# A change to a kernel

A Trainium2 kernel in Tile. Each change is traced through the code before it is run; then its result is given, and at the end why.

## The inputs

From the reference program:

~~~python
D_MODEL = 1024
BATCH = 1
SEQ = 1024
DEPTH = 1
D_MIX = D_MODEL
POOL_WINDOWS = (2, 4, 8, 16)
POOL_GROUPS = len(POOL_WINDOWS)
POOL_CH = 64
POOL_WIDTH = POOL_GROUPS * POOL_CH
MAX_WIN = max(POOL_WINDOWS)
HGRN_WIDTH = D_MIX - POOL_WIDTH
HGRN_HEAD_DIM = 128
HGRN_HEADS = HGRN_WIDTH // HGRN_HEAD_DIM
CHUNK = 64
D_FF = 4 * D_MODEL
RMS_EPS = 1e-5
IN_WIDTH = POOL_WIDTH + 4 * HGRN_WIDTH
GRID_W = 64
NA_HEADS = 8
NA_HEAD_DIM = 64
D_ATTN = NA_HEADS * NA_HEAD_DIM
NA_KH = 8
NA_KW = 16
Q_BLOCK_W = 16
K_BLOCK_W = 2 * NA_KW
N_COL_BLOCKS = GRID_W // Q_BLOCK_W
CONV_CH = 512
CONV_K = 31
D_FF_2 = 2816
FFN_CONV_K = 3
D_IN = 3 * D_ATTN + 2 * CONV_CH + 2 * D_MODEL
EPS = 1e-6
NEG = -1e30
_drawn_inputs = setup_inputs
def setup_inputs(seed=0):
    out = dict(first_inputs(seed))
    for name, value in second_inputs(seed + 1).items():
        if name != "x":
            out[name + "_2"] = value
    return out
def setup_inputs(seed=0):
    import zlib
    import numpy as np
    out = dict(_drawn_inputs(seed))
    spreads = {}
    factors = {'b_in_2': 7.935,
     'rpb_2': 7.892,
     'conv_dw_b_2': 8.0,
     'conv_ln_b_2': 21.567,
     'ffn_dw_b_2': 7.827,
     'conv_ln_g_2': 2.672}
    for name, (base, spread) in spreads.items():
        noise = np.random.default_rng([zlib.crc32(name.encode()), seed]).standard_normal(out[name].shape)
        drawn = base * np.exp(spread * noise) if base else spread * noise
        out[name] = __import__('jax').numpy.asarray(drawn.astype(out[name].dtype))
    for name, factor in factors.items():
        out[name] = (out[name] * factor).astype(out[name].dtype)
    return out
~~~

## The kernel

This version passes the check below. Parts that the changes do not touch are left out, as marked.

~~~python
from contextlib import ExitStack, contextmanager
import numpy as np
import concourse.bass as bass
import concourse.tile as tile
from concourse import mybir
F32 = mybir.dt.float32
F32R = mybir.dt.float32r
BF16 = mybir.dt.bfloat16
U8 = mybir.dt.uint8
AF = mybir.ActivationFunctionType
ALU = mybir.AluOpType
AX = mybir.AxisListType
P = 128
T = 1024
HN = 512
D = 1024
EPS1 = 1e-5
EPS2 = 1e-6
POOL_W = (2, 4, 8, 16)
LEVELS = (64, 32, 16, 8, 4, 2)
VECS = [
    ("g_mix", 8), ("lb", 6), ("g_hgrn", 6), ("pool_s", 2), ("g_mlp", 8), ("g_fin", 8),
# ... lines 23 to 26 left out
VOFF = {}
# ... lines 28 to 31 left out
NV = _o
HP_EVAC, HP_PREP, CONV_LATE = 300, 400, 1000
CH = ((0, 512), (512, 768), (768, 1024))
FB = dict(f=3, q=3, g=3)
ORDER = ("f0+q0 p0 v0 f1 g0 a00 c00 b00 a01 c01 b01 q1 a10 c10 g1 b10 a11 c11 f2 b11 v1 q2 g2 a20 c20 b20 f3 a21 c21 b21 q3 g3 "
         "a30 c30 b30 v2 a31 c31 f4 q4 g4 b31 a40 c40 b40 f5 q5 a41 c41 g5 b41 a50 c50 b50 a51 c51 p1 b51")
SQ = 1
KS = (2, 3, 4, 5, 0, 1, 6, 7)
CN = (5, 6, 8, 9)
OUTS = (((0, 1), (2, 3), (4, 5), (6, 7)), ((0, 1, 2, 3), (4, 5, 6, 7)), ((0, 1), (2, 3), (4, 5), (6, 7)))
ORD = (0, 1, 1, 1, 2, 2, 2, 2)
WA = 3
EA = "vvvvvvgg"
MA = (2, 2)
PA = (2, 2, 1)
SKEW = 2
SB = 4
FILL = (("cb0", "ca0", "q1", "k1"), ("cb1", "ca1", "q2", "k2"), ("cb2", "ca2", "q3", "k3"), ("cb3", "ca3"))
PG = (4, 6, 3, 3)
PAIRED = (0, 4, 1, 5, 2, 6, 3, 7)
LEAD, TRAIL = 2, 2
LEAD2 = 2
class Body:
    def __init__(self, ctx, tc, A):
        self.ctx, self.tc, self.nc, self.A = ctx, tc, tc.nc, A
        self.n = 0
        self.build()
    def nm(self, s="t"):
        self.n += 1
        return f"{s}_{self.n}"
    def pool(self, name, **kw):
        kw.setdefault("bufs", 1)
        if kw.get("space") != bass.MemoryType.DRAM:
            kw.setdefault("reuse_waits", "tile")
        return self.tc.tile_pool(name=name, **kw)
    def half(self, pool, tag, bufs=None, dt=F32):
        return pool.tile([P, HN], dt, tag=tag, name=self.nm(tag), **({} if bufs is None else dict(bufs=bufs)))
    def vec(self, name, i=0, n=1):
        return self.vecs[:, VOFF[name] + i:VOFF[name] + i + n]
    @contextmanager
    def psum(self, g, m=None, tag="m"):
        self.pmt = tag
        self.pmb = m or 8 - g
        with self.pool("pg", bufs=g, space=bass.MemoryType.PSUM) as self.pg, \
                self.pool("pm", bufs=8 - g, space=bass.MemoryType.PSUM) as self.pm:
            yield
    def eng(self, i):
        return self.nc.vector if EA[i] == "v" else self.nc.gpsimd
    def w_seq(self, seq):
        self.seq, self.wpos, self.wready = seq, 0, []
    def w_prep(self):
        nc = self.nc
        i = self.wpos + len(self.wready)
        with self.tc.high_priority(offset=HP_PREP):
            self.w_prep_(i)
    def w_prep_(self, i):
        nc = self.nc
        key, src = self.seq[i]
        if key[0] == "st":
            return self.st_prep(key, *src)
        raw = self.wp.tile([P, D], F32, tag="wraw", name=self.nm("wraw"), bufs=2)
        if key == ("p", 0):
            hi, lo = (self.xp.tile([P, D], F32R, tag=n, name=self.nm(n)) for n in ("whx", "wlx"))
        elif key[:2] == ("dn2", 5):
            hi, lo = self.big(self.H0, F32R, "whi"), self.big(self.H0, F32R, "wlo")
        else:
            hi = self.wp.tile([P, D], F32R, tag="whi", name=self.nm("whi"), bufs=2)
            lo = self.wp.tile([P, D], F32R, tag="wlo", name=self.nm("wlo"), bufs=2)
        nc.sync.dma_start(out=raw, in_=src)
        nc.scalar.activation(out=hi, in_=raw, func=AF.Copy)
        nc.vector.tensor_tensor(out=lo, in0=raw, in1=hi.bitcast(F32), op=ALU.subtract)
        self.wready.append((key, hi, lo))
    def st_prep(self, key, a1, a2):
        nc, ws = self.nc, self.ws
        tt = lambda o, a, b, op: nc.vector.tensor_tensor(out=o, in0=a, in1=b, op=op)
        raw = self.wp.tile([P, D], F32, tag="wraw", name=self.nm("wraw"), bufs=2)
        hi = self.wp.tile([P, D], F32R, tag="whi", name=self.nm("whi"), bufs=2)
        lo = self.wp.tile([P, D], F32R, tag="wlo", name=self.nm("wlo"), bufs=2)
        nu, ns, summed = self.wsb
        U = ws.tile([P, 2, HN], F32, tag="U", name=self.nm("U"), bufs=nu)
        A = ws.tile([P, HN], F32, tag="A", name=self.nm("A"), bufs=nu)
        V = ws.tile([P, 2, HN], F32, tag="V", name=self.nm("V"), bufs=1)
        nc.sync.dma_start(out=raw, in_=a1)
        nc.sync.dma_start(out=U[:, 1, :], in_=a2[:, 0:HN])
        nc.sync.dma_start(out=A, in_=a2[:, HN:D])
        if summed:
            nc.scalar.activation(out=hi, in_=raw, func=AF.Copy)
            nc.scalar.activation(out=lo, in_=hi.bitcast(F32), func=AF.Copy, scale=-1.0)
            nc.gpsimd.dma_start(out=lo, in_=a1, accum_op=ALU.add)
        else:
            nc.scalar.activation(out=hi, in_=raw, func=AF.Copy)
            tt(lo, raw, hi.bitcast(F32), ALU.subtract)
        tt(U[:, 0, :], U[:, 1, :], A, ALU.add)
        tt(V, U, raw[:, 0:HN].rearrange("p (o m) -> p o m", o=1).to_broadcast([P, 2, HN]), ALU.subtract)
        W = dict(A11=(hi[:, 0:HN], lo[:, 0:HN]), A12=(hi[:, HN:D], lo[:, HN:D]))
        for n, a in (("S2", V[:, 0, :]), ("S1", U[:, 0, :]), ("S3", V[:, 1, :]), ("A22", A), ("S4", V[:, 0, :])):
            if n == "S4":
                tt(a, raw[:, HN:D], a, ALU.subtract)
            sh = ws.tile([P, HN], F32R, tag="sh", name=self.nm("sh"), bufs=ns)
            sl = ws.tile([P, HN], F32R, tag="sl", name=self.nm("sl"), bufs=ns)
            nc.scalar.activation(out=sh, in_=a, func=AF.Copy)
            tt(sl, a, sh.bitcast(F32), ALU.subtract)
            W[n] = (sh, sl)
        W = {n: tuple(t.rearrange("p (k m) -> p k m", k=4) for t in w) for n, w in W.items()}
        self.wready.append((key, W, None))
    def factors(self, j, xr, g, pool, TA, TB):
        nc = self.nc
# ... lines 139 to 141 left out
        a, b = slice(0, HN), slice(HN, T)
        sub = lambda o, p, q: nc.vector.tensor_tensor(out=o, in0=p, in1=q, op=ALU.subtract)
        sub(y[:, b], x[:, b], y[:, b])
        sub(x[:, b], x[:, b], x[:, a])
        sub(x[:, a], x[:, a], y[:, b])
        sub(y[:, a], y[:, a], x[:, a])
        self.split(pool, x, dst=TA[j])
        self.split(pool, y, dst=TB[j])
    def right(self, h, TA, TB):
        half = lambda ts, c: [tuple(t[:, c * HN:c * HN + HN] for t in tt) for tt in ts]
        return dict(B11=half(h[:4], 0), B21=half(h[4:], 0), B22=half(h[4:], 1),
                    T2=half(TA, 0), T1=half(TA, 1), T4=half(TB, 0), T3=half(TB, 1))
    def strassen(self, keys, R, ends, tail):
        nc = self.nc
        def prod(p, w, x, first):
            for k in range(4):
                (wh, wl), (xh, xl) = w, x[k]
                for j, (a, b) in enumerate(((wh, xh), (wh, xl), (wl, xh))):
                    nc.tensor.matmul(out=p, lhsT=a[:, k, :], rhs=b, start=first and k == 0 and j == 0,
                                     stop=k == 3 and j == 2, skip_group_check=True)
        def keep(p):
            t = self.wa.tile([P, HN], F32, tag="abc", name=self.nm("abc"), bufs=self.wsb[1])
            with self.tc.high_priority(offset=HP_EVAC):
                nc.scalar.activation(out=t, in_=p, func=AF.Copy)
            return t
        def end(*a):
            with self.tc.high_priority(offset=HP_EVAC):
                ends(*a)
        bank = lambda: self.pg.tile([P, HN], F32, tag="g", name=self.nm("pg"))
        old = None
        for key in list(keys) + [None]:
            if key:
                W, _ = self.w_get(key)
                x, y, z = bank(), bank(), bank()
                prod(x, W["A11"], R["B11"], True)
                a = keep(x)
            else:
                tail()
            if old:
                k0, W0, x0, y0, b0, c0 = old
                prod(x0, W0["A22"], R["T4"], False)
                end(k0, 1, 0, x0, None)
            if key:
                prod(z, W["A12"], R["B21"], True)
                end(key, 0, 0, z, a)
            if old:
                prod(y0, W0["S4"], R["B22"], False)
                end(k0, 0, 1, y0, b0)
            if key:
                prod(x, W["S2"], R["T2"], False)
                b = keep(x)
                prod(y, W["S1"], R["T1"], True)
                prod(x, W["S3"], R["T3"], False)
                c = keep(x)
                end(key, 1, 1, y, c)
                old = (key, W, x, y, b, c)
    def w_get(self, key, ahead=1):
        while len(self.wready) < 1 + ahead and self.wpos + len(self.wready) < len(self.seq):
            self.w_prep()
        k, hi, lo = self.wready.pop(0)
        assert k == key, (k, key)
        self.wpos += 1
        return hi, lo
    def gemm(self, pairs, hs, p=None):
        nc = self.nc
        if p is None:
            p = self.pg.tile([P, HN], F32, tag="g", name=self.nm("pg"))
        n = len(pairs)
        for i, ((wh, wl), (xh, xl)) in enumerate(pairs):
            for j, (w, x) in enumerate(((wh, xh), (wh, xl), (wl, xh))):
                nc.tensor.matmul(out=p, lhsT=w, rhs=x[:, hs], start=(i == 0 and j == 0),
                                 stop=(i == n - 1 and j == 2))
        return p
    def held(self, key, X, evac, first, ahead):
        ps = []
        self.unit(key, X, lambda *a: ps.append(a), ahead=ahead)
        first()
        for a in ps:
            evac(*a)
    def unit(self, key, X, evac, order=None, tag="g", ahead=1):
        hi, lo = self.w_get(key, ahead)
        hi = hi.rearrange("p (k m) -> p k m", k=8)
        lo = lo.rearrange("p (k m) -> p k m", k=8)
        ks = order or range(8)
        for h in range(2):
            hs = slice(h * HN, h * HN + HN)
            p = None if tag == "g" else self.pm.tile([P, HN], F32, tag=tag, name=self.nm("pg"), bufs=MA[0])
            p = self.gemm([((hi[:, k, :], lo[:, k, :]), X[k]) for k in ks], hs, p)
            evac(h, hs, p)
    def pieces(self, key, X, evac, n):
        nc = self.nc
        hi, lo = (t.rearrange("p (k m) -> p k m", k=8) for t in self.w_get(key))
        done = 0
        for h in range(2):
            hs = slice(h * HN, h * HN + HN)
            p = self.pg.tile([P, HN], F32, tag="g", name=self.nm("pg"))
            for k in range(8):
                xh, xl = X[k]
                for j, (w, x) in enumerate(((hi, xh), (hi, xl), (lo, xh))):
                    nc.tensor.matmul(out=p, lhsT=w[:, k, :], rhs=x[:, hs], start=(k == 0 and j == 0), stop=(k == 7 and j == 2))
                    done += 1
                    if k == 7 and j == 2:
# ... lines 244 to 247 left out
    def big(self, pool, dt=F32, name="h"):
        return pool.tile([P, T], dt, tag="h", name=self.nm(name), bufs=16)
    def two_units(self, keys, X, evacs, order=range(8)):
        nc = self.nc
        w = [tuple(t.rearrange("p (k m) -> p k m", k=8) for t in self.w_get(key, ahead=1 - i)) for i, key in enumerate(keys)]
        ps = [[self.pg.tile([P, HN], F32, tag="g", name=self.nm("pg")) for h in range(2)] for _ in keys]
# ... lines 254 to 262 left out
        for u in range(2):
            for h in range(2):
                with self.tc.high_priority(offset=HP_EVAC):
                    evacs[u](h, slice(h * HN, h * HN + HN), ps[u][h])
    def split(self, pool, src, g=None, dst=None, eng=None):
        nc = self.nc
        hi, lo = dst or (self.big(pool, F32R, "hi"), self.big(pool, F32R, "lo"))
        if g is None:
            nc.scalar.activation(out=hi, in_=src, func=AF.Copy)
            (eng or nc.vector).tensor_tensor(out=lo, in0=src, in1=hi.bitcast(F32), op=ALU.subtract)
        else:
            self.last_hi = nc.scalar.activation(out=hi, in_=src, func=AF.Copy, scale=g)
            nc.vector.scalar_tensor_tensor(out=lo, in0=src, scalar=g, in1=hi.bitcast(F32),
                                           op0=ALU.mult, op1=ALU.subtract)
        return hi, lo
    def newton_rstd(self, pool, out, ss, shape, scale, eps, tag):
# ... lines 279 to 282 left out
        else:
            v = pool.tile(shape, F32, tag=tag + "v", name=self.nm("rv"))
            t = pool.tile(shape, F32, tag=tag + "t", name=self.nm("rt"))
# ... lines 286 to 291 left out
        nc.vector.tensor_tensor(out=out, in0=out, in1=t, op=ALU.mult)
    def sumsq(self, pool, acc, src, first, scale=None, eng=None):
        nc = self.nc
        eng = eng or nc.gpsimd
        if first:
            nc.scalar.activation(out=acc, in_=src, func=AF.Square, **({} if scale is None else dict(scale=scale)))
        else:
            q = pool("sq")
            nc.scalar.activation(out=q, in_=src, func=AF.Square, **({} if scale is None else dict(scale=scale)))
            eng.tensor_tensor(out=acc, in0=acc, in1=q, op=ALU.add)
    def bcast_sum(self, acc, h):
        p = self.pm.tile([P, HN], F32, tag=self.pmt, name=self.nm("pss"), bufs=self.pmb)
        self.nc.tensor.matmul(out=p, lhsT=self.ones, rhs=acc[:, h * HN:h * HN + HN], start=True, stop=True)
        return p
    def build(self):
        ctx, tc, nc, A = self.ctx, self.tc, self.nc, self.A
        E = ctx.enter_context
        self.cp = E(self.pool("cp"))
        self.wp = E(self.pool("wp"))
        self.H0 = E(self.pool("H0"))
        cp = self.cp
        nc.scalar.preload_act_table_set("natural_log_exp_and_others")
        self.vecs = cp.tile([P, NV], F32, tag="vecs", name="vecs")
        with tc.high_priority(offset=4 * HP_PREP):
            nc.sync.dma_start(out=self.vecs, in_=A["vecs"])
        self.ident = cp.tile([P, P], F32, tag="ident", name="ident")
        self.ones = cp.tile([P, P], F32, tag="ones", name="ones")
        nc.vector.memset(self.ones, 1.0)
        self.w_seq(self.sequence())
        x1 = E(self.tc.tile_pool(name="dr", bufs=1, space=bass.MemoryType.DRAM))
        self.xbd = x1.tile([8, P, T], F32, tag="xb", name="xbd")
        self.rfd = x1.tile([P, T], F32, tag="rf", name="rfd")
        self.yd = x1.tile([4, P, T], F32, tag="yd", name="yd")
        self.vd = x1.tile([T, 512], F32, tag="vd", name="vd")
        self.xd = [x1.tile([P, T], F32, tag=f"xd{m}", name=f"xd{m}") for m in range(8)]
        self.x2d = [x1.tile([P, T], F32, tag=f"xe{m}", name=f"xe{m}") for m in range(8)]
        self.ad2 = [x1.tile([P, T], F32, tag=f"ae{m}", name=f"ae{m}") for m in range(22)]
        self.ad = [x1.tile([P, T], F32, tag=f"ad{m}", name=f"ad{m}") for m in range(32)]
        with self.psum(PG[0], MA[1]):
            self.block1_mixer()
        self.H1 = E(self.pool("H1"))
# ... lines 333 to 335 left out
    def sequence(self):
        A = self.A
        seq = []
# ... lines 339 to 350 left out
        W = A["w_in2"]
# ... lines 352 to 360 left out
        up2 = lambda r: [(("up2", j), A["w_up2"][j]) for i in r for j in (i, 22 + i)]
# ... lines 362 to 368 left out
    def merge_order(n):
        g = lambda *ms: [("gate", m) for m in ms]
        w = lambda *ms: [("out", m) for m in ms]
        if n == "ga":
            return g(0, 1, 2, 3) + w(0, 1) + g(4, 5) + w(2) + g(6, 7) + w(3)
        return g(0, 1) + w(0) + g(2, 3) + w(1) + g(4, 5) + w(2) + g(6, 7) + w(3)
    G2 = [(0, 2), (2, 6), (6, 10), (10, 14), (14, 18), (18, 22)]
    def block1_mixer(self):
        tc, nc, A = self.tc, self.nc, self.A
        with ExitStack() as ctx:
            E = ctx.enter_context
            ap = E(self.pool("ap"))
            self.ap = ap
            self.mask = cp_mask = ap.tile([P, 8, P], U8, tag="mask", name="mask")
            self.seg = ap.tile([P, HN], F32, tag="seg", name="seg")
            self.PTs = []
            for i in range(2):
                t = ap.tile([P, HN], F32, tag=f"PT{i}", name=f"PT{i}")
# ... lines 387 to 389 left out
            X = []
            self.rB = self.cp.tile([P, T], F32, tag="rB", name="rB1")
            self.rT = ap.tile([P, 8], F32, tag="rT", name="rT1")
            with self.pool("xp") as xp:
                acc = xp.tile([P, T], F32, tag="acc", name="acc")
# ... lines 395 to 397 left out
                for k in range(8):
                    xt = xp.tile([P, T], F32, tag="xt", name=self.nm("xt"), bufs=8)
# ... lines 400 to 409 left out
                hm = xp.tile([P, 8, P], F32, tag="hm", name="hm")
                nc.sync.dma_start(out=hm, in_=A["hmask"])
                nc.gpsimd.tensor_copy(out=cp_mask, in_=hm)
                t4 = lambda n: xp.tile([P, T], F32, tag="sq", name=self.nm("sq"), bufs=3)
# ... lines 414 to 419 left out
                pt = self.pm.tile([P, HN], F32, tag="m", name="ptok", bufs=self.pmb)
# ... lines 421 to 424 left out
            lbt = cp_lb = ap.tile([P, 4, 6], F32, tag="lbt", name="lbt")
# ... lines 426 to 459 left out
    def hgrn_v(self, p, X):
# ... lines 461 to 463 left out
        V = self.ap.tile([P, 2080], F32, tag="V", name=self.nm("V"), bufs=2)[:, 0:2048].rearrange("p (j v) -> p j v", j=8)
        for j in range(8):
            if j % 2 == 0:
                ps = self.pg.tile([P, 2, 256], F32, tag="g", name=self.nm("pv"))
# ... lines 468 to 477 left out
    def hgrn_evac(self, hd, kind):
        nc, tp = self.nc, self.tp
        def evac(h, hs, p):
            t = self.half(tp, kind, FB[kind])
            nc.vector.tensor_tensor(out=t, in0=p, in1=self.rB[:, hs], op=ALU.mult)
            self.st[(kind, hd, h)] = t
        return evac
    def hgrn_mix(self, hd, h):
# ... lines 486 to 490 left out
        tt = lambda e, o, a, b, op: e.tensor_tensor(out=o, in0=a, in1=b, op=op)
        SUB, ADD, MUL = ALU.subtract, ALU.add, ALU.mult
        def log_sigmoid(x, o, e):
            act(out=e, in_=x, func=AF.Abs)
            act(out=e, in_=e, func=AF.Exp, scale=-1.0)
            act(out=e, in_=e, func=AF.Ln, bias=1.0)
            dve.scalar_tensor_tensor(out=o, in0=x, scalar=0.0, in1=e, op0=ALU.min, op1=SUB)
# ... lines 498 to 526 left out
        eb = tp.tile([P, 4, 2], F32, tag="eb", name=self.nm("eb"), bufs=2)
        act(out=eb, in_=b4[:, :, :, 63], func=AF.Exp)
        et = tp.tile([P, 4], F32, tag="et", name=self.nm("et"), bufs=2)
        tt(dve, et, eb[:, :, 0], eb[:, :, 1], MUL)
        PT = self.PTs[self.pti]
        self.pti = 1 - self.pti
        PT3 = PT.rearrange("p (b t) -> p b t", b=4)
        def scores(lt, rt, lv, w=None):
            n = P if w is None else 64
            ps = self.pm.tile([P, 4, n], F32, tag="sc", name=self.nm("psc"), bufs=MA[0])
            for j in range(4):
                js = slice(j * P, j * P + P)
                r = rt[:, js] if w is None else rt[:, js].rearrange("p (n c s) -> p n c s", c=2, s=w)[:, :, 1, :]
                nc.tensor.matmul(out=ps[:, j, :], lhsT=lt[:, js], rhs=r, start=True, stop=True)
            o, m = PT3, self.mask[:, lv:lv + 1, :].to_broadcast([P, 4, P])
            if w is not None:
                o, m = (a.rearrange("p j (n c s) -> p j n c s", c=2, s=w)[:, :, :, 1, :] for a in (o, m))
                ps = ps.rearrange("p j (n s) -> p j n s", s=w)
            dve.copy_predicated(out=o, mask=m, data=ps)
        scores(kf, sq, 7)
        scores(kf, qf, 6, 1)
        kx = tp.tile([P, 4, 64], F32, tag="kx", name=self.nm("kx"), bufs=2)
        tt(dve, kx, b4[:, :, 0, 63:64].to_broadcast([P, 4, 64]), c4[:, :, 0, :], SUB)
        act(out=kx, in_=kx, func=AF.Exp)
        ps = self.pm.tile([P, 4, 64], F32, tag="sc", name=self.nm("psc"), bufs=MA[0])
# ... lines 552 to 573 left out
        pk = self.pm.tile([P, 4, P], F32, tag="m", name=self.nm("pk"), bufs=self.pmb)
        for j in range(4):
            nc.tensor.transpose(out=pk[:, j, :], in_=ke[:, j * P:j * P + P], identity=self.ident)
        kt = tp.tile([P, 4, P], F32, tag="kt", name=self.nm("kt"))
        act(out=kt, in_=pk, func=AF.Copy)
        yield
        V = self.V[hd // 2]
        vs = slice((hd % 2) * P, (hd % 2) * P + P)
        pd = self.pm.tile([P, 4, P], F32, tag="m", name=self.nm("pd"), bufs=self.pmb)
        for j in range(4):
            nc.tensor.matmul(out=pd[:, j, :], lhsT=kt[:, j, :], rhs=V[:, h * 4 + j, vs], start=True, stop=True)
        S = tp.tile([P, 4, P], F32, tag="S", name=self.nm("S"), bufs=2)
# ... lines 586 to 597 left out
        po = self.pm.tile([P, 4, P], F32, tag="m", name=self.nm("po"), bufs=self.pmb)
# ... lines 599 to 610 left out
        sqo = tp.tile([P, 4, P], F32, tag="on", name=self.nm("sqo"), bufs=2)
        act(out=sqo, in_=po, func=AF.Square)
        ss = tp.tile([P, 4], F32, tag="ss", name=self.nm("ss"), bufs=2)
        dve.tensor_reduce(out=ss, in_=sqo, axis=AX.X, op=ALU.add)
        rs = tp.tile([P, 4], F32, tag="rs", name=self.nm("rs"), bufs=2)
        self.newton_rstd(tp, rs, ss, [P, 4], 1.0 / P, EPS1, "nh")
        on = tp.tile([P, 4, P], F32, tag="on", name=self.nm("on"), bufs=2)
        dve.tensor_tensor(out=on, in0=po, in1=rs.rearrange("p (j o) -> p j o", o=1).to_broadcast([P, 4, P]), op=MUL)
        pt = self.pm.tile([P, 4, P], F32, tag="m", name=self.nm("pt"), bufs=self.pmb)
        for j in range(4):
            nc.tensor.transpose(out=pt[:, j, :], in_=on[:, j, :], identity=self.ident)
        if h == 0:
            self.Y[2 + hd] = self.ap.tile([P, T], F32, tag="y", name=self.nm("y"), bufs=4)
# ... lines 624 to 629 left out
    def pool_prep(self):
        nc, A = self.nc, self.A
        self.rc = self.ap.tile([P, 2, 16], F32, tag="rc", name="rc")
        nc.gpsimd.dma_start(out=self.rc, in_=A["rcnt"])
        self.bd = self.ap.tile([P, 2, P], F32, tag="bd", name="bd")
        nc.gpsimd.memset(self.bd, 0.0)
        for g in range(4):
            o = (g % 2) * 64
            nc.gpsimd.dma_start(out=self.bd[o:o + 64, g // 2, o:o + 64], in_=A["pool_w"][g])
    PAD = 16
    def pool_evac(self, i):
        PAD = self.PAD
        u = self.us[i] = self.ap.tile([P, 2080], F32, tag="V", name=self.nm("us"), bufs=2)
        self.nc.vector.memset(u[:, 0:PAD], 0.0)
        def evac(h, hs, p):
            self.nc.vector.tensor_tensor(out=u[:, PAD + h * HN:PAD + h * HN + HN], in0=p, in1=self.rB[:, hs], op=ALU.mult)
        return evac
    def pool_mix(self, i):
# ... lines 648 to 650 left out
        r = self.ap.tile([P, T], F32, tag="y", name=self.nm("y"), bufs=4)
        self.Y[i] = r
        wins = POOL_W[2 * i:2 * i + 2]
        add = lambda o, a, b: nc.vector.tensor_tensor(out=o, in0=a, in1=b, op=ALU.add)
        if i == 0:
            add(s[:, 1:], u[:, 1:], u[:, :-1])
# ... lines 657 to 666 left out
        for gg in range(2):
            ps_ = slice(gg * 64, gg * 64 + 64)
            nc.vector.scalar_tensor_tensor(out=m[ps_, 16:], in0=r[ps_, 16:], scalar=1.0 / wins[gg], in1=u[ps_, PAD + 16:],
                                           op0=ALU.mult, op1=ALU.subtract)
        nc.vector.tensor_tensor(out=m[:, 0:16], in0=r[:, 0:16], in1=rc[:, i, :], op=ALU.mult)
        nc.vector.tensor_tensor(out=m[:, 0:16], in0=m[:, 0:16], in1=u[:, PAD:PAD + 16], op=ALU.subtract)
        for h in range(2):
            hs = slice(h * HN, h * HN + HN)
            p = self.pm.tile([P, HN], F32, tag="m", name=self.nm("pp"), bufs=self.pmb)
            nc.tensor.matmul(out=p, lhsT=bd[:, i, :], rhs=m[:, hs], start=True, stop=True)
            nc.scalar.activation(out=r[:, hs], in_=p, func=AF.Copy, scale=self.vec("pool_s", i))
    def stats_rB(self, pool, acc, eps, out=None):
        if out is None:
            out = self.rB = self.cp.tile([P, T], F32, tag="rB", name=self.nm("rB"))
        for h in range(2):
            ps = self.bcast_sum(acc, h)
            self.newton_rstd(pool, out[:, h * HN:h * HN + HN], ps, [P, HN], 1.0 / D, eps, "nr")
    def down(self, keys, nk, nm, xr, act, after=None):
        nc = self.nc
        m = 0
        for key in keys:
            hi, lo = (t.rearrange("p (m k c) -> p m k c", m=nm, k=nk) for t in self.w_get(key))
            for i in range(nm):
                for h in range(2):
# ... lines 691 to 696 left out
    def block1_ffn(self):
        nc, A = self.nc, self.A
        H0, H1 = self.H0, self.H1
        with self.pool("o1") as o1:
            Y = [None] * 8
            ks = KS
            t4 = lambda n: o1.tile([P, T], F32, tag="t4", name=self.nm(n), bufs=4)
            for k in ks:
                y = self.Y[k]
                if 2 <= k < 6:
                    y = self.big(H0, F32, "yr")
                    nc.sync.dma_start(out=y, in_=self.yd[k - 2])
                Y[k] = self.split(H0, y)
            xr, h = [None] * 8, [None] * 8
            acc = t4("acc")
            def out1(m):
                xi = t4("xi")
                nc.sync.dma_start(out=xi, in_=A["xT"][m])
                x = xr[m] = o1.tile([P, T], F32, tag="xr", name=self.nm("xr"), bufs=8)
                def evac(hh, hs, p):
                    nc.vector.tensor_tensor(out=x[:, hs], in0=p, in1=xi[:, hs], op=ALU.add)
                return evac
            def after1(m):
                h[m] = self.split(H1, xr[m], self.vec("g_mlp", m))
                nc.scalar.dma_start(out=self.xd[m], in_=xr[m])
                self.sumsq(t4, acc, xr[m], m == 0)
# ... lines 723 to 727 left out
            def finish(i, r, hs):
                nc.scalar.activation(out=r, in_=r, func=AF.Square)
                nc.scalar.dma_start(out=self.ad[i][:, hs], in_=r)
            def up(i, t4, ahead=1, first=None):
                rr = t4("r")
                def evac(hh, hs, p):
                    r = rr[:, hs]
                    nc.vector.scalar_tensor_tensor(out=r, in0=p, scalar=0.0, in1=self.rB[:, hs], op0=ALU.max, op1=ALU.mult)
                    finish(i, r, hs)
                if first:
                    self.held(("up1", i), h, evac, first, ahead)
                else:
                    self.unit(("up1", i), h, evac, ahead=ahead)
            TA, TB = ([(self.big(H0, F32R, "th"), self.big(H0, F32R, "tl")) for _ in range(4)] for _ in range(2))
            for i in range(LEAD):
                up(i, t4, 1 if i < LEAD - 1 else 0, None if i else lambda: self.stats_rB(t4, acc, EPS1))
                for j in (0, 1, 2, 3) if i == 0 else ():
                    self.factors(j, xr, "g_mlp", H0, TA, TB)
        self.wsb = (2, 4, False)
        with self.pool("wa") as self.wa, self.pool("ws") as self.ws:
            R = self.right(h, TA, TB)
            def ends(key, i, c, p, a):
                hs = slice(c * HN, c * HN + HN)
                r = self.wa.tile([P, HN], F32, tag="r", name=self.nm("r"), bufs=4)
                src = p
                if a is not None:
                    nc.vector.tensor_tensor(out=r, in0=p, in1=a, op=ALU.add)
                    src = r
                nc.vector.scalar_tensor_tensor(out=r, in0=src, scalar=0.0, in1=self.rB[:, hs], op0=ALU.max, op1=ALU.mult)
                finish(key[1] + i, r, hs)
            def tail():
                up(32 - TRAIL, lambda n: self.big(H0, F32, n))
            self.strassen([("st", m) for m in range(LEAD, 32 - TRAIL, 2)], R, ends, tail)
        with self.pool("xr") as xp, self.pool("tb") as tb:
            t4 = lambda n: tb.tile([P, T], F32, tag="t4", name=self.nm(n), bufs=4)
            acts = {}
            def load(g):
                for i in range(4 * g, 4 * g + 4):
                    r = self.big(H1 if 0 < g < 7 else H0, F32, "r")
                    nc.sync.dma_start(out=r, in_=self.ad[i])
                    acts[i] = self.split(H0, r)
# ... lines 769 to 772 left out
            for m in range(8):
                xr.append(xp.tile([P, T], F32, tag="xr", name=self.nm("xr"), bufs=8))
                nc.sync.dma_start(out=xr[m], in_=self.xd[m])
            gg = self.cp.tile([P, 8], F32, tag="gg", name="gg")
            nc.vector.tensor_tensor(out=gg, in0=self.vec("g_fin", 0, 8), in1=self.vec("g_n1", 0, 8), op=ALU.mult)
            gs = self.cp.tile([P, 8], F32, tag="gs", name="gs")
            g2 = self.cp.tile([P, 8], F32, tag="g2", name="g2")
# ... lines 780 to 786 left out
            def after(m):
                self.sumsq(t4, acc1, xr[m], m == 0, gs[:, m:m + 1], eng=nc.vector)
                h1.append(self.split(H1, xr[m], gg[:, m:m + 1]))
                nc.gpsimd.dma_start(out=self.xbd[m], in_=xr[m])
                self.sumsq(t4, accf, xr[m], m == 0)
# ... lines 792 to 797 left out
            self.rT = self.cp.tile([P, 8], F32, tag="rT2", name="rT2")
            pt = self.pm.tile([P, HN], F32, tag="m", name="ptok2", bufs=self.pmb)
# ... lines 800 to 806 left out
    KBASE = (0, 8, 24, 32)
    KTYPE = (0, 1, 1, 2)
    def block2_mixer(self):
        nc, A = self.nc, self.A
        H0, H1, h1 = self.H0, self.H1, self.h1
# ... lines 812 to 835 left out
        with self.pool("c2") as c2:
# ... lines 837 to 839 left out
            with self.psum(6):
                TA, TB = ([(self.big(H1, F32R, "th"), self.big(H1, F32R, "tl")) for _ in range(4)] for _ in range(2))
# ... lines 842 to 847 left out
    def t4(self, n):
        return self.c2.tile([P, T], F32, tag="t4", name=self.nm(n), bufs=4)
    def merge(self, cs, attn):
        nc, A = self.nc, self.A
        H0, H1 = self.H0, self.H1
        mg = lambda n: self.c2.tile([P, T], F32, tag="mg", name=self.nm(n), bufs=8)
        M = [mg("mg") for _ in range(8)]
# ... lines 855 to 862 left out
                    def evac(h, hs, p):
                        nc.vector.tensor_tensor(out=t[:, hs], in0=p, in1=self.rB[:, hs], op=ALU.mult)
                        nc.scalar.activation(out=t[:, hs], in_=t[:, hs], func=AF.Sigmoid, bias=self.vec(b, m))
# ... lines 866 to 891 left out
        for m in PAIRED:
# ... lines 893 to 896 left out
            def evac(h, hs, p):
                nc.vector.tensor_tensor(out=x[:, hs], in0=p, in1=xi[:, hs], op=ALU.add)
# ... lines 899 to 901 left out
            self.sumsq(self.t4, acc, x, m == 0)
        self.stats2 = lambda: self.stats_rB(self.t4, acc, EPS2)
    def conv3(self, j, u, c):
        nc = self.nc
        w = lambda k: self.vec("fw", 3 * j + k)
        nc.scalar.activation(out=c, in_=u, func=AF.Identity, scale=w(1), bias=self.vec("fb", j))
        nc.vector.scalar_tensor_tensor(out=c[:, 1:], in0=u[:, :-1], scalar=w(0), in1=c[:, 1:], op0=ALU.mult, op1=ALU.add)
        nc.vector.scalar_tensor_tensor(out=c[:, :-1], in0=u[:, 1:], scalar=w(2), in1=c[:, :-1], op0=ALU.mult, op1=ALU.add)
        if j < 22:
            self.gelu = nc.scalar.activation(out=c, in_=c, func=AF.Gelu)
        return c
    def gated(self, i, cg, cv):
        nc = self.nc
        nc.vector.tensor_tensor(out=cv, in0=cv, in1=cg, op=ALU.mult)
        nc.gpsimd.dma_start(out=self.ad2[i], in_=cv)
    def up2(self, i, tile, ahead=1, first=None):
        nc = self.nc
        c = []
        for j in (i, 22 + i):
            u = tile("u")
            def evac(h, hs, p):
                nc.vector.tensor_tensor(out=u[:, hs], in0=p, in1=self.rB[:, hs], op=ALU.mult)
            if first and j < 22:
                self.held(("up2", j), self.h2, evac, first, 1)
            else:
                self.unit(("up2", j), self.h2, evac, ahead=1 if j < 22 else ahead)
            c.append(self.conv3(j, u, tile("c")))
            if j >= 22:
                self.gated(i, *c)
            yield
    def block2_ffn(self, TA, TB):
        nc, A = self.nc, self.A
        H0, H1 = self.H0, self.H1
        tag = lambda pool, t, n: lambda name: pool.tile([P, T], F32, tag=t, name=self.nm(name), bufs=n)
        self.wsb = (1, 3, True)
        with self.psum(6), self.pool("ws2") as self.ws, self.pool("wa2") as self.wa:
            u, c = tag(self.wa, "u", 3), tag(self.wa, "c", 2)
            us, cs = {}, {}
            def ends(key, r, h, p, a):
# ... lines 941 to 945 left out
                src = p
                if a is not None:
                    nc.vector.tensor_tensor(out=t[:, hs], in0=p, in1=a, op=ALU.add)
                    src = t[:, hs]
                nc.vector.tensor_tensor(out=t[:, hs], in0=src, in1=self.rB[:, hs], op=ALU.mult)
                if whole:
                    with self.tc.high_priority(offset=-HP_EVAC):
                        cs[k] = self.conv3(22 * r + i, us.pop(k), c("c"))
                        if (i, 1 - r) in cs:
                            self.gated(i, cs.pop((i, 0)), cs.pop((i, 1)))
            two = self.up2(21, lambda n: self.big(H1, F32, n))
            self.strassen([("st", i) for i in range(LEAD2, 21)], self.right(self.h2, TA, TB), ends, lambda: next(two))
            for _ in two:
                pass
        with self.pool("c3") as self.c2:
            self.down2()
    def down2(self):
        nc, A = self.nc, self.A
        H0, H1 = self.H0, self.H1
        acts = {}
        def load(g):
            for i in range(*self.G2[g]):
                r = self.big(H0 if g else H1, F32, "r")
                nc.sync.dma_start(out=r, in_=self.ad2[i])
                acts[i] = self.split(H1, r)
        xr = []
        load(0)
        for m in range(8):
            xr.append(self.c2.tile([P, T], F32, tag="mg", name=self.nm("xr"), bufs=8))
            nc.sync.dma_start(out=xr[m], in_=self.x2d[m])
        with self.psum(6):
            for g, (a, b) in enumerate(self.G2[:5]):
                load(g + 1)
                self.down([("dn2", g, i) for i in range(4 if g else 2)], b - a, 2 if g else 4, xr,
                          [acts.pop(k) for k in range(a, b)])
        with self.psum(3):
            self.last([acts.pop(k) for k in range(*self.G2[5])], xr)
    def last(self, act, xr):
        nc, A = self.nc, self.A
        H0, H1 = self.H0, self.H1
        w = [tuple(t.rearrange("p (m k c) -> p m k c", m=2, k=4) for t in self.w_get(("dn2", 5, i), ahead=min(WA, 3 - i))) for i in range(4)]
        acc = self.t4("accf")
        with self.tc.issue_after(self.gelu.ins):
            nc.scalar.preload_act_table_set("natural_log_exp_and_others")
        todo = []
        rb = [None] * len(CH)
        def count(c, q):
            t0, t1 = CH[c]
            n = (t1 - t0) // P
            rb[c] = ps = self.pm.tile([P, HN], F32, tag="m", name=self.nm("pss"), bufs=self.pmb)[:, 0:n]
            for j in range(n):
                for e, a in enumerate((acc[:, t0:t1], q)):
                    nc.tensor.matmul(out=ps[:, j:j + 1], lhsT=a[:, j * P:j * P + P], rhs=self.ones[:, 0:1],
                                     start=e == 0, stop=e == 1)
        def stats(c):
            t0, t1 = CH[c]
            n = (t1 - t0) // P
            r = self.c2.tile([P, n], F32, tag="rt", name=self.nm("rt"), bufs=2)
            self.newton_rstd(self.c2, r, rb[c], [P, n], 1.0 / D, EPS2, "nf")
            rb[c] = self.pm.tile([P, HN], F32, tag="m", name=self.nm("prb"), bufs=self.pmb)[:, 0:t1 - t0]
            for j in range(n):
                nc.tensor.matmul(out=rb[c][:, j * P:j * P + P], lhsT=r[:, j:j + 1].to_broadcast([P, P]), rhs=self.ident,
                                 start=True, stop=True)
        def out(c, ms):
            t0, t1 = CH[c]
            o = self.big(H0, F32, "o").rearrange("p (m t) -> p m t", t=t1 - t0)[:, 0:len(ms), :]
            for i, m in enumerate(ms):
                nc.vector.scalar_tensor_tensor(out=o[:, i, :], in0=xr[m][:, t0:t1], scalar=self.vec("g_f", m), in1=rb[c],
                                               op0=ALU.mult, op1=ALU.mult)
            nc.sync.dma_start(out=A["outT"][ms[0]:ms[-1] + 1, :, t0:t1].rearrange("m p t -> p m t"), in_=o)
        for c, (t0, t1) in enumerate(CH):
            hs, n = slice(t0, t1), t1 - t0
            add = nc.vector if c == len(CH) - 1 else nc.gpsimd
            for m in range(8):
                hi, lo = w[m // 2]
                x = xr[m][:, hs]
                p = self.pg.tile([P, HN], F32, tag="g", name=self.nm("pg"))[:, 0:n]
# ... lines 1023 to 1050 left out
    def conv_gate(self, i, sg):
        nc, c1 = self.nc, self.cp1
        def evac(h, hs, p):
            t = self.half(c1, "ct", 3)
            nc.vector.tensor_tensor(out=t, in0=p, in1=self.rB[:, hs], op=ALU.mult)
            nc.scalar.activation(out=t, in_=t, func=AF.Sigmoid, bias=self.vec("b_cb", i))
            sg[h] = t
        return evac
    def conv_val(self, i, sg, u):
        nc = self.nc
        def evac(h, hs, p):
            nc.vector.tensor_tensor(out=u[:, hs], in0=p, in1=self.rB[:, hs], op=ALU.mult)
            nc.vector.scalar_tensor_tensor(out=u[:, hs], in0=u[:, hs], scalar=self.vec("b_ca", i), in1=sg[h],
                                           op0=ALU.add, op1=ALU.mult)
        return evac
    def conv31(self, i, u):
        nc = self.nc
        c = self.big(self.H0, F32, "cv")
        w = lambda k: self.vec("cw", i * 31 + k)
        nc.vector.tensor_scalar(out=c, in0=u, scalar1=w(15), scalar2=self.vec("cb", i), op0=ALU.mult, op1=ALU.add)
        for k in (15 + s * d for d in range(1, 16) for s in (1, -1)):
            d = k - 15
            o = slice(max(0, -d), T - max(0, d))
            s = slice(max(0, d), T - max(0, -d))
            nc.vector.scalar_tensor_tensor(out=c[:, o], in0=u[:, s], scalar=w(k), in1=c[:, o], op0=ALU.mult, op1=ALU.add)
        return c
    def conv_norm(self, cs):
        nc = self.nc
        big = lambda n: self.big(self.H0, F32, n)
# ... lines 1080 to 1104 left out
    def v2(self):
        nc, c1 = self.nc, self.cp1
        for vp in range(2):
            w = [tuple(t.rearrange("p (k m) -> p k m", k=4) for t in self.w_get(("v2", 2 * vp + i), ahead=2 - i)) for i in range(2)]
            def part(ps, j, ks):
                js = slice(j * P, j * P + P)
                for k in ks:
                    wh, wl = w[k // 4]
                    xh, xl = self.h1[k]
                    for e, (x, ww) in enumerate(((xh, wh), (xh, wl), (xl, wh))):
                        nc.tensor.matmul(out=ps[:, j % 2, :], lhsT=x[:, js], rhs=ww[:, k % 4, :],
                                         start=(k + e + j % 2 == 0), stop=(j % 2 == 1 and k == 7 and e == 2))
            for js in ((0, 1, 2, 3, 4, 5), (6, 7)) if vp == 0 else ((0, 1), (2, 3), (4, 5), (6, 7)):
                ps = [self.pg.tile([P, 2, 256], F32, tag="g", name=self.nm("pv")) for _ in js[::2]]
# ... lines 1119 to 1129 left out
        def evac(h, hs, p):
            t = self.half(c1, "qt", 2)
            nc.vector.tensor_tensor(out=t, in0=p, in1=self.rB[:, hs], op=ALU.mult)
            nc.vector.tensor_scalar(out=t, in0=t, scalar1=self.vec(b, i), scalar2=f, op0=ALU.add, op1=ALU.mult)
            th, tl = hi[:, hs], lo[:, hs]
            if n == "q2":
                th, tl = (a.rearrange("p (n r c) -> p r n c", n=4, r=8) for a in (th, tl))
                t = t.rearrange("p (r n c) -> p r n c", n=4, r=8)
            nc.scalar.activation(out=th, in_=t, func=AF.Copy)
            nc.vector.tensor_tensor(out=tl, in0=t, in1=th.bitcast(F32), op=ALU.subtract)
        return (n, i), self.h1, evac
    def att_items(self, i, h, qk, V, o):
# ... lines 1142 to 1146 left out
        sm = c1.tile([P, 8], F32, tag="sm", name=self.nm("sm"), bufs=2)
        def finish():
            rec = c1.tile([P, 8], F32, tag="rec", name=self.nm("rec"), bufs=2)
            nc.vector.reciprocal(out=rec, in_=sm)
            on = c1.tile([P, 4, 2, 64], F32, tag="on", name=self.nm("on"))
            nc.vector.tensor_tensor(out=on, in0=po[0].rearrange("p n (d f) -> p n d f", d=2),
                                    in1=rec.rearrange("p (n d o) -> p n d o", d=2, o=1).to_broadcast([P, 4, 2, 64]), op=ALU.mult)
            pt = self.pm.tile([P, 4, P], F32, tag="pp", name=self.nm("pto"), bufs=PA[1])
            for n in range(4):
                nc.tensor.transpose(out=pt[:, n, :], in_=on[:, n].rearrange("p d f -> p (d f)"), identity=self.ident)
            nc.scalar.activation(out=grid(o, 8 * h, 8, 0, 64).rearrange("p r (n c) -> p n r c", n=4),
                                 in_=pt.rearrange("p n (r c) -> p n r c", c=16), func=AF.Identity, bias=self.vec("b_v", i))
        for it in range(8):
# ... lines 1160 to 1162 left out
            if (hd, ty) not in bias:
                bt = c1.tile([P, 384], F32, tag="bt", name=self.nm("bt"), bufs=6)
                nc.sync.dma_start(out=bt, in_=self.A["bias"][2 * i + hd, 3 * h + ty])
                bias[(hd, ty)] = bt
            if hd == 0:
                kb = self.KBASE[n]
                psc2 = [self.pm.tile([P, 384], F32, tag="sc", name=self.nm("psc"), bufs=PA[0]) for _ in range(2)]
# ... lines 1170 to 1175 left out
            s = c1.tile([P, 384], F32, tag="s", name=self.nm("s"), bufs=SB)
            mx = c1.tile([P, 1], F32, tag="mx", name=self.nm("mx"), bufs=4)
# ... lines 1178 to 1180 left out
            def second(n=n, s=s, ps_=ps_, it=it):
                if it == 0:
                    po.append(self.pm.tile([P, 4, P], F32, tag="po", name=self.nm("pao"), bufs=PA[2]))
                ppt = self.pm.tile([P, 3, P], F32, tag="pp", name=self.nm("ppt"), bufs=PA[1])
                for kt in range(3):
                    nc.tensor.transpose(out=ppt[:, kt, :], in_=s[:, kt * P:kt * P + P], identity=self.ident)
                pT = c1.tile([P, 3, P], F32, tag="pT", name=self.nm("pT"), bufs=2)
                nc.scalar.activation(out=pT, in_=ppt, func=AF.Copy)
                for kt in range(3):
                    nc.tensor.matmul(out=po[0][:, n, ps_], lhsT=pT[:, kt, :], rhs=V[h + kt][:, n, ps_], start=(kt == 0), stop=(kt == 2))
# ... lines 1191 to 1195 left out
    def attention(self, i, q, k, out):
        nc, c1, A = self.nc, self.cp1, self.A
        V = []
        for rg in range(4):
            v = c1.tile([P, 4, P], F32, tag="V2", name=self.nm("V2"), bufs=5)
# ... lines 1201 to 1214 left out
def f32(a):
    return np.ascontiguousarray(np.asarray(a, dtype=np.float32))
def tiles_km(w, mt):
    K, M = w.shape
    return np.ascontiguousarray(w.reshape(K // P, P, M // mt, mt).transpose(2, 1, 0, 3)).reshape(M // mt, P, -1)
def pack_down(w, nm):
    K, M = w.shape
    t = w.reshape(K // P, P, M // (P * nm), nm, P).transpose(2, 1, 3, 0, 4)
    return np.ascontiguousarray(t).reshape(M // (P * nm), P, -1)
def place_bias(rpb):
    R = np.full((8, 2, 3, 8, 16, 12, 32), -1e30, np.float32)
# ... lines 1226 to 1240 left out
def lay_out(I):
    R = {}
# ... lines 1243 to 1276 left out
def constants():
    C = {}
# ... lines 1279 to 1293 left out
def kernel(**inputs):
# ... lines 1295 to 1299 left out
    A = {n: nc.dram_tensor(n, a.shape, F32, kind="ExternalInput").ap() for n, a in arrays.items()}
    A["outT"] = nc.dram_tensor("outT", (8, P, T), F32, kind="ExternalOutput").ap()
# ... lines 1302 to 1307 left out
~~~

## The check

Each version is built for the chip and then run in the instruction-level simulator with its race detector on. The run must end, and the outputs must be finite and agree with the reference within bounds. A version can fail by a data race, a semaphore race, a deadlock, NaN or inf, wrong values, a read of memory that it has not written, or a refusal by the build. The simulator fills memory that was never written with NaN and refuses most reads of bytes that still belong to an earlier tile. Tile gives a tile its slot at its first write; tiles of one tag take their slots in the order in which the code first writes them, while other ready work may be reordered; a deadlock over slots is found when the kernel is built. The race detector takes semaphore waits and drains, with what follows from them, as order. Queue order serves between TensorE's matmuls and transposes, except in the row-tile case below; on another engine it does not order a compute instruction's write after an earlier compute instruction's read, whatever the distance. It also counts as data races, when nothing orders them, two engines on one PSUM bank and 32-partition quadrant, reads included; two matmuls from different row tiles of one tiling mode into one bank and quadrant; and two Pool instructions in which different Q7 cores both read or both write the same 16 partitions, the cores being counted from each operand's start partition. A wait on an engine's compute instruction covers its earlier compute instructions. Most reads of SBUF or PSUM bytes last written under another tensor's name are refused, padding included.

## Change 1, to the kernel above

~~~diff
--- before.py
+++ after.py
@@ -50,6 +50,7 @@
 PG = (4, 6, 3, 3)
 PAIRED = (0, 4, 1, 5, 2, 6, 3, 7)
 LEAD, TRAIL = 2, 2
+HP_OUT = 300
 LEAD2 = 2
 class Body:
     def __init__(self, ctx, tc, A):
@@ -104,6 +105,7 @@
     def st_prep(self, key, a1, a2):
         nc, ws = self.nc, self.ws
         tt = lambda o, a, b, op: nc.vector.tensor_tensor(out=o, in0=a, in1=b, op=op)
+        first = self.seq[self.wpos + len(self.wready) - 1][0][0] != "st"
         raw = self.wp.tile([P, D], F32, tag="wraw", name=self.nm("wraw"), bufs=2)
         hi = self.wp.tile([P, D], F32R, tag="whi", name=self.nm("whi"), bufs=2)
         lo = self.wp.tile([P, D], F32R, tag="wlo", name=self.nm("wlo"), bufs=2)
@@ -111,9 +113,9 @@
         U = ws.tile([P, 2, HN], F32, tag="U", name=self.nm("U"), bufs=nu)
         A = ws.tile([P, HN], F32, tag="A", name=self.nm("A"), bufs=nu)
         V = ws.tile([P, 2, HN], F32, tag="V", name=self.nm("V"), bufs=1)
-        nc.sync.dma_start(out=raw, in_=a1)
-        nc.sync.dma_start(out=U[:, 1, :], in_=a2[:, 0:HN])
-        nc.sync.dma_start(out=A, in_=a2[:, HN:D])
+        loads = [(raw, a1), (U[:, 1, :], a2[:, 0:HN]), (A, a2[:, HN:D])]
+        for o, a in loads[1:] + loads[:1] if first else loads:
+            nc.sync.dma_start(out=o, in_=a)
         if summed:
             nc.scalar.activation(out=hi, in_=raw, func=AF.Copy)
             nc.scalar.activation(out=lo, in_=hi.bitcast(F32), func=AF.Copy, scale=-1.0)
@@ -126,7 +128,7 @@
         W = dict(A11=(hi[:, 0:HN], lo[:, 0:HN]), A12=(hi[:, HN:D], lo[:, HN:D]))
         for n, a in (("S2", V[:, 0, :]), ("S1", U[:, 0, :]), ("S3", V[:, 1, :]), ("A22", A), ("S4", V[:, 0, :])):
             if n == "S4":
-                tt(a, raw[:, HN:D], a, ALU.subtract)
+                self.st_made = tt(a, raw[:, HN:D], a, ALU.subtract).ins
             sh = ws.tile([P, HN], F32R, tag="sh", name=self.nm("sh"), bufs=ns)
             sl = ws.tile([P, HN], F32R, tag="sl", name=self.nm("sl"), bufs=ns)
             nc.scalar.activation(out=sh, in_=a, func=AF.Copy)
@@ -171,7 +173,8 @@
         old = None
         for key in list(keys) + [None]:
             if key:
-                W, _ = self.w_get(key)
+                W, _ = self.w_get(key, ahead=1 if old else 0)
+                made = self.st_made
                 x, y, z = bank(), bank(), bank()
                 prod(x, W["A11"], R["B11"], True)
                 a = keep(x)
@@ -183,7 +186,10 @@
                 end(k0, 1, 0, x0, None)
             if key:
                 prod(z, W["A12"], R["B21"], True)
-                end(key, 0, 0, z, a)
+                with ExitStack() as e:
+                    if not old:
+                        e.enter_context(self.tc.issue_after(made))
+                    end(key, 0, 0, z, a)
             if old:
                 prod(y0, W0["S4"], R["B22"], False)
                 end(k0, 0, 1, y0, b0)
@@ -703,10 +709,11 @@
             t4 = lambda n: o1.tile([P, T], F32, tag="t4", name=self.nm(n), bufs=4)
             for k in ks:
                 y = self.Y[k]
-                if 2 <= k < 6:
-                    y = self.big(H0, F32, "yr")
-                    nc.sync.dma_start(out=y, in_=self.yd[k - 2])
-                Y[k] = self.split(H0, y)
+                with self.tc.high_priority(offset=HP_OUT if k < 6 and k != 1 else 0):
+                    if 2 <= k < 6:
+                        y = self.big(H0, F32, "yr")
+                        nc.sync.dma_start(out=y, in_=self.yd[k - 2])
+                    Y[k] = self.split(H0, y)
             xr, h = [None] * 8, [None] * 8
             acc = t4("acc")
             def out1(m):
@@ -953,7 +960,7 @@
                         cs[k] = self.conv3(22 * r + i, us.pop(k), c("c"))
                         if (i, 1 - r) in cs:
                             self.gated(i, cs.pop((i, 0)), cs.pop((i, 1)))
-            two = self.up2(21, lambda n: self.big(H1, F32, n))
+            two = self.up2(21, lambda n: (u if n == "u" else c)(n))
             self.strassen([("st", i) for i in range(LEAD2, 21)], self.right(self.h2, TA, TB), ends, lambda: next(two))
             for _ in two:
                 pass
~~~

### Trace

1. The hunks, in the diff's order.
   - `HP_OUT = 300` is a new constant.
   - `st_prep` gets `first`, read from `self.seq`. The three loads into `raw`, `U[:, 1, :]` and `A` are reordered when `first` holds.
   - The S4 subtract on `V[:, 0, :]` is stored as `self.st_made`.
   - `strassen` calls `w_get(key, ahead=1 if old else 0)` and reads `made`.
   - The first key's `end(key, 0, 0, z, a)` runs under `issue_after(made)`.
   - `block1_ffn` raises the priority of the loads and splits of `Y[k]`, tag "h" of H0.
   - In `block2_ffn`, `up2(21, ...)` takes its tiles from tags "u" (3 slots) and "c" (2 slots) of pool `wa2`, instead of `big(H1)` with 16 slots.

2. Does `first` index correctly? `w_prep` computes `i = wpos + len(wready)` and calls `st_prep` before appending, so `i - 1` is the preceding entry. Entries are `(key, src)`, so `[0][0]` is the key's kind. In block 1 the preceding key is `("up1", 1)`, which gives True; for the second "st" key it gives False. All three loads still write the same tiles before any reader in code order, and the V build reads `raw` and `U` through tracked dependences. Closed.

3. Is `st_made` set before it is read? On the first trip `old` is None, so `ahead=0`. The loop in `w_get` runs while `len(wready) < 1`, so it preps key 0 if it is not there yet. `st_prep` then leaves `st_made` pointing at key 0's S4 subtract. On the second trip `wready` is empty and `ahead=1`, so keys 1 and 2 are prepped. `made` is then reassigned but unused, since `old` is set. The `.ins` attribute is also how `self.gelu.ins` is used. Closed.

4. Can the late prep of key 1 jam the slots? Tag "whi" has 2 slots. Key 2's `hi` waits for key 0's, last read by `prod(z, W["A12"], ...)` on trip 0, which comes earlier in code. Tag "sh" is still written in key order 0, 1, 2. With 3 slots in block 2, the A22 tile of key 0 waits for the S2 product, whose bank `x` needs only `keep(x)`. No reader moved behind a later writer. Closed.

5. Can `issue_after(made)` close a cycle? The added edge makes the VectorE instructions of the first `end` follow the S4 subtract. That subtract needs `raw`, and the S2 split's reads of `V[:, 0, :]`. It writes V, not an "sh" tile. If it sits behind A22's `sl` subtract in block 2, that one waits for the S2 product. The S2 product needs `a = keep(x)`, which does not need `end`. The bank held by `z` is one of six in the block-2 pool, and `x, y, z` take three. No path returns to `end`. Closed.

6. Does the `HP_OUT` priority change slot order in H0? The loop creates four `yr` tiles and sixteen hi/lo tiles on tag "h", still first written in code order 2, 3, 4, 5, 0, 1, 6, 7. Each `yr` is released by its own split, so the last four tiles find slots as before. Priority alters only which ready work goes first. Closed.

7. Now the last hunk. `up2` is a generator whose `tile("u")` and `tile("c")` now resolve to `u("u")` and `c("c")` of `self.wa`. The list `c = []` inside `up2` is a separate name from the closure's `c`, so the names resolve. The tile shapes, `[P, T]` F32, are those that `big` gave.

8. Tag "c" in steady state. For an old key i-1, `end(k0, 1, 0, x0, None)` supplies the missing half of (i-1, 1), so its `conv3` writes `c("c")`. Then `end(k0, 0, 1, y0, b0)` supplies the missing half of (i-1, 0), and its `conv3` writes the second `c("c")`. Then `gated` reads both, multiplies into the (i-1, 1) tile and stores it by DMA. Peak demand is 2 tiles of 2 slots. Lines 941 to 945 of `ends` are left out, but `us.pop(k)`, `c("c")` and the `gated` call are printed, and the two last products fix when each half can exist.

9. Tag "u" on the last trip (`key` None, `old` = key 20). The pending tiles are (20, 0), half 0 from `end(key, 0, 0)`, and (20, 1), half 1 from `end(key, 1, 1)`. `tail()` opens the u tile of j = 21, giving 3 of 3. No further u tile is written before those for key 20 are consumed. This tag alone holds.

10. Tag "c" on the last trip. `else: tail()` comes before `if old:`, and `tail` is `lambda: next(two)`. It runs `up2` through j = 21: `unit`, then `c.append(self.conv3(j, u, tile("c")))`, then, as j < 22, straight to `yield`.
    - First write 1: c(21), the gate. Its final reader is `self.gated(i, *c)` at j = 43, which runs only in `for _ in two`, after `strassen` has returned.
    - First write 2: c(20, 1), from `end(k0, 1, 0)`. Its earlier occupants, key 19's tiles, are freed by gated(19). Both slots are now held.
    - First write 3: c(20, 0), from `end(k0, 0, 1)`. It needs a third slot.
    - First write 4: c(43), from the resumed generator.

11. Can either holder let go before write 3? c(20, 1) is released after gated(20), and `gated(i, cs.pop((i, 0)), cs.pop((i, 1)))` reads c(20, 0), which is write 3 itself. c(21) is released after gated(21), which reads c(43). That is write 4 of the same tag, and first writes of one tag go in code order, so it cannot precede write 3. Each release therefore depends on write 3, and write 3 depends on a release.

12. Could reordering or priority dissolve it? `high_priority(offset=-HP_EVAC)` only cancels the raised priority around `conv3`. Even if the order within the tag were free, the two gate/value pairs would have to be taken one pair at a time, while the code writes c(21), then (20, 1), then (20, 0). Before the change, c(21) lay in H1's tag "h", so the two slots of "c" served only key 20. The cycle comes from the last hunk alone.

13. Weighing. Steps 2 to 6 leave load order, prep depth, the issue edge and the priority sound, and the u tag reaches its limit exactly. The c tag needs three simultaneously live tiles in two slots on every schedule. Slots are assigned while the kernel is built, so the cycle should be met there, before any race or value check. The forecast is a deadlock over the slots of tag "c" in `wa2`.

Verdict before the run: it deadlocks (chance of passing: 3 in 100).

### Result

The version deadlocked.

~~~text
DeadlockException: Deadlock detected!
Tile c_3001_18105 (needed by I-18106, InstActivation from kernel.py::914) is waiting for a slot of tag 'c' of pool 'wa2' (bufs=2); all of that tag's slots are held by c_2999_18069, c_3000_18087.
Tile whi_3047_18313 (needed by I-18316, InstActivation from kernel.py::102) is waiting for a slot of tag 'whi' of pool 'wp' (bufs=2); all of that tag's slots are held by whi_3004_18114, whi_3036_18243.
Tile wraw_3076_18468 (needed by I-18471, InstDMACopy from kernel.py::101) is waiting for a slot of tag 'wraw' of pool 'wp' (bufs=2); all of that tag's slots are held by wraw_3046_18312, wraw_3069_18406.
Tile pg_3044_18296 (needed by I-18297, InstMatmult from kernel.py::218) is waiting for a slot of tag 'g' of pool 'pg' (bufs=6); all of that tag's slots are held by pg_3038_18248, pg_3039_18256, pg_3040_18264, pg_3041_18272, pg_3042_18280, pg_3043_18288.
Tile hi_3064_18396 (needed by I-18398, InstActivation from kernel.py::277) is waiting for a slot of tag 'h' of pool 'H1' (bufs=16); all of that tag's slots are held by hi_3010_18186, hi_3013_18192, hi_3024_18220, hi_3027_18226, hi_3030_18232, hi_3033_18238, hi_3058_18384, hi_3061_18390, lo_3011_18187, lo_3014_18193, lo_3025_18221, lo_3028_18227, lo_3031_18233, lo_3034_18239, lo_3059_18385, lo_3062_18391.
If the tiles on a line above must be live at the same time, raise bufs= for their tag or give some of them another tag.
  line 1309, in kernel: with tile.TileContext(nc) as tc:
~~~

## Trying a fix

Steps 10 and 11 found it. `c_3001_18105` is most likely c(20, 0), `c_2999_18069` c(21) and `c_3000_18087` c(20, 1), by naming order. c(21) needs a place outside the two slots; H1 held it before, without new space. The other lines are probably the resulting backlog.

~~~diff
--- before.py
+++ after.py
@@ -961,5 +961,5 @@
                         if (i, 1 - r) in cs:
                             self.gated(i, cs.pop((i, 0)), cs.pop((i, 1)))
-            two = self.up2(21, lambda n: (u if n == "u" else c)(n))
+            two = self.up2(21, lambda n: u(n) if n == "u" else self.big(H1, F32, n))
             self.strassen([("st", i) for i in range(LEAD2, 21)], self.right(self.h2, TA, TB), ends, lambda: next(two))
             for _ in two:
~~~

Tag "c" again serves only the `ends` pairs, two tiles in two slots, so gated(20) can run without c(21). H1 takes two tiles where the kernel that passed took four, and no pool grows. Tag "u" stays at 3 of 3, and its j = 21 tile ends with its own `conv3`. What remains is a fault in the prep, `issue_after` or priority hunks that the deadlock hid, such as a race; their traced dependences make that unlikely. Chance of passing: 88 in 100.

The patched version passed the check.

The pass confirms that the slot fault was the only one that the check found: with both `c` tiles of unit 21 in H1, the kernel builds and its values agree (it was not run on a chip). The patch cures the fault. It gives up the part of the last hunk that moved the `c` tiles; the `u` tiles stay in `wa2`. Raising tag `c` to 3 slots is another place to mend, if the space allows, which was not tried.

## Why change 1 failed

The deciding rule is that first writes of one tag go in code order, and a slot is freed only after its tile's last access, read or write. It comes from the check's statement and from the trace's reading of the code.

Before the change, `big(H1)` gave the tiles of `up2(21, ...)` slots of H1's tag `h`. The gate tile that waits across the `yield` therefore took neither of the 2 slots of tag `c`.

On a chip. The build stops while the instructions are being ordered, so no program exists and nothing reaches a chip.

The trace in hindsight. The forecast was right; steps 10 and 11 decided it, and they hold.

Step 2's `("up1", 1)` rests on the left-out `sequence`. Step 8 leans partly on the left-out start of `ends`; the patched version, whose loop still takes its `c` tiles from 2 slots, bears out that two suffice there.

The patched version keeps everything else in the change. Its pass shows that the load order, `ahead=0`, `issue_after(made)`, the `HP_OUT` priority and the three slots of tag `u` pass the check together; no run tested one of them alone.

To carry over. When a generator's tiles are moved into a tag shared with a loop, count the tiles live across its `yield`, including those the loop's final trip writes before the generator resumes. Count each tag by itself: here `u` fitted 3 in 3 while `c` needed 3 in 2.
